# A change to a kernel

A Trainium2 kernel in raw Bass. Each change is traced through the code before it is run; then its result is given, and at the end why.

## The inputs

From the reference program:

~~~python
D_MODEL = 1024
BATCH = 1
SEQ = 256
DEPTH = 2
HEAD_DIM = 64
A_Q_HEADS = 8
A_KV_HEADS = 2
A_GROUP = A_Q_HEADS // A_KV_HEADS
WINDOW = 128
BLOCK = 128
ROPE_THETA = 500000.0
ROPE_DIM = HEAD_DIM // 4
A_WIDTH = A_Q_HEADS * HEAD_DIM
KV_WIDTH = A_KV_HEADS * HEAD_DIM
B_GROUPS = 8
B_GROUP_DIM = 64
B_WIDTH = B_GROUPS * B_GROUP_DIM
CHUNK = 128
EVEN_IN_WIDTH = A_WIDTH + 2 * KV_WIDTH + 2 * B_WIDTH
EVEN_MIX_WIDTH = A_WIDTH + B_WIDTH
POOL_WINDOWS = (2, 4, 8, 16)
POOL_GROUPS = len(POOL_WINDOWS)
POOL_WIDTH = D_MODEL
POOL_GROUP_DIM = POOL_WIDTH // POOL_GROUPS
MEM_LEN = 256
X_HEADS = 4
X_HEAD_DIM = D_MODEL // X_HEADS
N_EXPERTS = 16
N_EXPERT_GROUPS = 4
EXPERTS_PER_GROUP = N_EXPERTS // N_EXPERT_GROUPS
TOP_K = 2
D_EXPERT = D_MODEL // 2
ALPHA = (2.0 * DEPTH) ** 0.25
BETA = (8.0 * DEPTH) ** -0.25
LN_EPS = 1e-5
GRID_W = 64
CTX_LEN = 256
N_MIXERS = 3
Q_BLOCK = 128
ROPE_BASE = 10000.0
NORM_EPS = 1e-6
DIFF_DH = 64
DIFF_HEADS = D_MODEL // (2 * DIFF_DH)
def setup_inputs(seed=0):
    out = dict(first_inputs(seed))
    for name, value in second_inputs(seed + 1).items():
        if name != "x":
            out[name + "_2"] = value
    return out
def setup_inputs(seed=0):
    import zlib
    import numpy as np
    out = dict(_drawn_inputs(seed))
    spreads = {}
    factors = {'l0_sinks': 8.0,
     'l0_sgu_ln_b': 5.392,
     'ada_b_2': 3.25,
     'norm1_g_2': 8.0,
     'norm2_g_2': 6.848,
     'diff_q_norm_2': 8.0,
     'diff_k_norm_2': 8.0,
     'diff_lambda_q1_2': 64.0,
     'diff_lambda_k1_2': 64.0,
     'diff_lambda_q2_2': 8.0,
     'diff_lambda_k2_2': 8.0,
     'diff_subln_2': 8.0,
     'gqa_q_norm_2': 8.0,
     'gqa_k_norm_2': 8.0}
    for name, (base, spread) in spreads.items():
        noise = np.random.default_rng([zlib.crc32(name.encode()), seed]).standard_normal(out[name].shape)
        drawn = base * np.exp(spread * noise) if base else spread * noise
        out[name] = jnp.asarray(drawn.astype(out[name].dtype))
    for name, factor in factors.items():
        out[name] = (out[name] * factor).astype(out[name].dtype)
    return out
~~~

## The kernel

This version passes the check below. Parts that the changes do not touch are left out, as marked.

~~~python
from contextlib import ExitStack
import math
import numpy as np
import concourse.bass as bass
from concourse import mybir
F32 = mybir.dt.float32
F32R = mybir.dt.float32r
I32 = mybir.dt.int32
ACT = mybir.ActivationFunctionType
ALU = mybir.AluOpType
AXX = mybir.AxisListType.X
P = 128
TOK = 256
NT = TOK // P
D = 1024
KC = D // P
# ... lines 17 to 19 left out
F_EXPERT, N_EXP = 512, 16
# ... lines 21 to 61 left out
def landed(s):
    kinds = [kind for kind, _ in SEQUENCE[s % RAW:s + 1:RAW]]
# ... lines 64 to 76 left out
class Count:
# ... lines 78 to 82 left out
    def get(self, name):
        return self.n.get(name, 0)
    def add(self, name, k=1):
        self.n[name] = self.get(name) + k
    def at(self, name, offset=0):
        value = self.get(name) + offset
        return value if self.i is None else self.i * self.stride[name] + value
    def enter(self, i):
        self.i, self.entered = i, dict(self.n)
    def lo(self, n):
        return n + 1 if self.i is None else self.i * LOOP_TILES + n + 1
# ... lines 94 to 102 left out
def build(nc, A, out):
    ctx = ExitStack()
    with ctx:
# ... lines 106 to 117 left out
        X = sb("X", [P, NT, D])
# ... lines 119 to 128 left out
        PB = sb("PB", [P, 4, 512])
        PT = sb("PT", [P, 2, 4, TOK])
        PRM = sb("PRM", [P, 2, D])
        TAB = sb("TAB", [P, 512])
# ... lines 133 to 139 left out
        rw_hi = sb("rw_hi", [P, KC, N_EXP], F32R)
# ... lines 141 to 163 left out
        PS = ctx.enter_context(nc.psum_tensor("PS", [P, 8, 512], F32))
# ... lines 165 to 169 left out
        wb_full, wb_freed = sem("wb_full"), sem("wb_freed")
        y_freed = sem("y_freed")
# ... lines 172 to 185 left out
        prm_used = sem("prm_used")
        ada_used = sem("ada_used")
        mod_ready = sem("mod_ready")
        fill_freed = sem("fill_freed")
        head_copied, head_summed, head_root = sem("head_copied"), sem("head_summed"), sem("head_root")
        mod_out, mod_in = sem("mod_out"), sem("mod_in")
        input_landed, bias_landed = sem("input_landed"), sem("bias_landed")
        route_ready = sem("route_ready")
        moe_landed = [sem(f"moe_landed{i}") for i in range(MOE_RING)]
        expert_sems = ["used",
                       "made", "x_full", "x_ready",
                       "map_full", "map_ready",
                       "silu_done", "h_ready",
                       "ht_full", "ht_ready",
                       "o_hi", "o_ready",
                       "y_full"]
        gs = [{name: sem(f"l{layer}_{name}") for name in expert_sems} for layer in range(2)]
        result_ready = sem("result_ready")
        out_done = sem("out_done")
        PBf = PB[:, :, :].rearrange("p a b -> p (a b)")
        KTf = KT[:, :, :].rearrange("p a b -> p (a b)")
        Vf = V[:, :, :].rearrange("p a b -> p (a b)")
        PTf = PT[:, :, :, :].rearrange("p a b c -> p (a b c)")
        PRMf = PRM[:, :, :].rearrange("p a b -> p (a b)")
        rtf = rt[:, :, :, :].rearrange("p a b c -> p (a b c)")
        mod_sums = [PTf[:, 1024 * layer + 512:1024 * layer + 1024] for layer in range(2)]
        mod_staged = [QT[0:96, 0, layer * P:(layer + 1) * P] for layer in range(2)]
        mod_bank = PS[:, 7, :]
        QTf = QT[:, :, :].rearrange("p a b -> p (a b)")
# ... lines 215 to 220 stand in the diff
        XC = HC
        head_squares = [PB[:, j, :] for j in range(2)]
        head_rows = [PB[:, 2 + j, :] for j in range(2)]
        head_rstd = [PTf[:, j * 512:(j + 1) * 512] for j in range(2)]
        head_terms = [PTf[:, (2 + j) * 512:(3 + j) * 512] for j in range(2)]
        def q_column(kind, i, g):
            t, at = (i // 8, 2 * (i % 8) + g) if kind == "diff" else (i % 2, i // 2)
            return q_scale[:, t, at:at + 1]
        def q_bank(k_tiles):
            return head_bank(k_tiles, 0)
        def head_bank(j, what):
            return PS[:, 2 * (j % 2) + what, :]
        silu_buf = PBf[:, 0:512].rearrange("p (s t) -> p s t", s=2)
        he_buf = PBf[:, 512:1024].rearrange("p (s t) -> p s t", s=2)
        Hf = H[:, :, :].rearrange("p a b -> p (a b)")
        moe_extra = [Hf[:, 0:TILE], Hf[:, TILE:2 * TILE], Vf[:, 0:TILE], Vf[:, TILE:2 * TILE]]
        xe = [KTf[:, j * D:(j + 1) * D].rearrange("p (k s) -> p k s", s=P) for j in range(2)]
        hid_t = KTf[:, 2048:2560].rearrange("p (j s) -> p j s", s=P)
        onehot = PBf[:, 0:256].rearrange("p (t e s) -> p t e s", t=NT, e=2)
        onehot_t = PBf[:, 0:256].rearrange("p (t s) -> p t s", t=NT)
        hid_silu = PBf[:, 512:1024]
        hid = PBf[:, 1024:1536]
        slot_map = at_lo[:, 2:4, :]
        o_parts = [at_hi[:, 4 * j:4 * j + 4, :].rearrange("p a b -> p (a b)") for j in range(2)]
        Xk = X[:, :, :].rearrange("p t (c q i) -> p t c i q", c=4, i=2)
        all_xt = PTf.rearrange("p (k s) -> p k s", s=TOK)
        all_silu = QT[:, :, :].rearrange("p a b -> p (a b)")
        all_h = KTf[:, 0:2048]
        all_ht = KTf[:, 2048:4096].rearrange("p (e j s) -> p e j s", e=2, j=4)
# ... lines 250 to 304 left out
        for _, n, rows in mod_parts:
            loads.append((mod_sums[0][rows, :], bias[0, n]))
# ... lines 307 to 309 left out
        def _(sp):
            c = Count()
            def slot_wait(s):
# ... lines 313 to 315 left out
                elif s >= RAW:
# ... lines 317 to 320 left out
            def mods_until(end):
                while c.get("ada") < end:
# ... lines 323 to 325 left out
                    rows = ada[layer].rearrange("(i r) (g w) -> i (r g) w", r=32, g=4)
                    sp.dma_start(raw[:, s % RAW, 0:MOD_COLS], rows[i]).then_inc(raw_landed[s % RAW], 16)
                    c.add("ada")
            def load(pieces):
# ... lines 330 to 333 left out
                for dst, src in pieces(raw[:, slot, :]):
                    sp.dma_start(dst, src).then_inc(raw_landed[slot], 16)
# ... lines 336 to 349 left out
            def gated(gate, up, down, n_f, late):
# ... lines 351 to 374 left out
                if late is not None:
# ... lines 376 to 384 left out
            def moe(layer):
# ... lines 386 to 389 left out
                def load_expert(rows):
# ... lines 391 to 394 left out
                    elif MOE_RAW <= slot < MOE_EXTRA:
                        slot_wait(order_of(dense) + at - MOE_RAW)
                    elif MOE_EXTRA <= slot < 12:
# ... lines 398 to 401 left out
                    for j in range(2):
                        sp.dma_start(t[:, j * D:(j + 1) * D], rows[j]).then_inc(moe_landed[slot], 16)
# ... lines 404 to 435 left out
            sp.dma_start(X[:, :, :], A["x"][0].rearrange("(t p) d -> p t d", p=P)).then_inc(input_landed, 16)
            gemm(A["l0_w_in"], 0, D)
            for dst, src in loads[N_COLIN:]:
                sp.dma_start(dst, src, allow_slow_non_contiguous=True).then_inc(setup_landed, 16)
            for layer in range(2):
# ... lines 441 to 444 left out
                else:
                    cols512(A["l1_w_in"], 0)
                    modulation_columns(0)
                    sp.dma_start(HL, A["ctx_2"][0].rearrange("(t p) d -> p t d", p=P)).then_inc(x_landed, 16)
                    cols512(A["l1_w_in"], 512)
                    for _, n, rows in mod_parts:
                        sp.dma_start(mod_sums[1][rows, :], bias[1, n]).then_inc(bias_landed, 16)
# ... lines 452 to 481 left out
            sp.dma_start(out[0].rearrange("(t p) d -> p t d", p=P), X[:, :, :]).then_inc(out_done, 16)
# ... lines 483 to 485 left out
        def _(pool):
# ... lines 487 to 496 left out
            def lo_until(end, head=0):
                for _ in range(head):
                    lo()
                loops = (end - c.get("tile")) // LOOP_TILES
                with pool.Fori(0, loops) as i:
                    c.enter(i)
                    for _ in range(LOOP_TILES):
                        lo()
                    c.leave(loops)
                while c.get("tile") < end:
# ... lines 507 to 509 left out
        def _(pe):
            c = Count()
            def mods(end):
                if 0 == c.get("ada") < end:
                    pe.wait_ge(wb_freed, 7)
                while c.get("ada") < end:
# ... lines 516 to 520 left out
                                        raw[:, s % RAW, n * 512:(n + 1) * 512], start=a % MOD_TILES == 0, stop=a % MOD_TILES == MOD_TILES - 1)
                    ins.then_inc(ada_used, 1)
                    c.add("ada")
            def tile_wait():
                if c.get("tile") < MOE_AT[1]:
                    mods(ADA_USED[c.get("tile")])
                pe.wait_ge(lo_done, c.lo(c.get("tile")))
                slot = c.get("tile") % RING
                return w_hi[:, slot, :], w_lo[:, slot, :]
            def tile_end(ins):
                ins.then_inc(tile_used, 1)
                c.add("tile")
            def wb_wait():
                if c.get("wb") >= 3:
                    pe.wait_ge(wb_freed, c.at("wb", -2 if c.get("wb") < WB_FIRST else -3))
                bank = PS[:, wb_bank(c.get("wb")), :]
                c.add("wb")
                return bank
            def y_wait(pairs=1):
                if c.get("y") + pairs > 2:
                    pe.wait_ge(y_freed, c.get("y") + pairs - 2)
                at = c.get("y")
                c.add("y", pairs)
                return at % 2
            def parts(dst, s_hi, s_lo, m_hi, m_lo, first, last):
                pe.matmul(dst, s_hi, m_hi, start=first, stop=False)
                pe.matmul(dst, s_hi, m_lo, start=False, stop=False)
                return pe.matmul(dst, s_lo, m_hi, start=False, stop=last)
            def at_wait():
                pe.wait_ge(wb_freed, c.at("wb"))
# ... lines 551 to 565 stand in the diff
                x_hi, x_lo = ats[at]
                for group in range(groups):
                    pair = y_wait()
                    tiles = width * KC // TILE
                    for h in range(tiles):
                        hi, lo = tile_wait()
                        nk = KC // tiles
                        rows_apart = by_rows and group == groups - 1 and h == tiles - 1
                        order = [(kk, t) for t in range(NT) for kk in range(nk)] if rows_apart else \
                            [(kk, t) for kk in range(nk) for t in range(NT)]
                        for kk, t in order:
                            k = h * nk + kk
                            ins = parts(PS[:, 2 * pair + t, 0:width],
                                        x_hi[:, k, t * P:(t + 1) * P], x_lo[:, k, t * P:(t + 1) * P],
                                        hi[:, kk * width:(kk + 1) * width], lo[:, kk * width:(kk + 1) * width],
                                        k == 0, k == KC - 1)
                            if rows_apart and (kk, t) == (nk - 1, 0):
                                ins.then_inc(rows_full, 1)
                        tile_end(ins)
            def gemm_t(tiles, at=0, own_bank=None):
                x_hi, x_lo = ats[at]
                for _ in range(tiles):
                    bank = wb_wait() if own_bank is None else own_bank
                    hi, lo = tile_wait()
                    for m in range(2):
                        for k in range(KC):
                            w0 = k * 256 + m * P
                            ins = parts(bank[:, m * TOK:(m + 1) * TOK], hi[:, w0:w0 + P], lo[:, w0:w0 + P],
                                        x_hi[:, k, :], x_lo[:, k, :], k == 0, k == KC - 1)
                    tile_end(ins)
            def heads_t(k_tiles, q_tiles, wide, turned, at=0, odd=0):
                freed, free = c.get("wb"), c.get("y")
                def sums(j):
                    c.add("head")
                    if j == 0:
                        pe.wait_ge(y_freed, free)
# ... lines 602 to 623 left out
            def tables(wide):
                transpose_src()
                bank = wb_wait()
                for j in range(4):
                    src = TAB[:, j % 2 * 256 + j // 2 * P:j % 2 * 256 + j // 2 * P + P] if wide else PB[:, 0, j * P:(j + 1) * P]
                    ins = pe.transpose(bank[:, j * P:(j + 1) * P], src, ident[:, :])
                ins.then_inc(wb_full, 1)
                c.add("wb", 1 - wide)
            def gemm_late(groups):
                for _ in range(groups):
# ... lines 634 to 642 left out
            def gated(n_f, at=0, between=None, late=None, last=None, by_rows=False):
# ... lines 644 to 654 left out
                def dn(first, end):
# ... lines 656 to 662 left out
                    rows_apart = by_rows and end
                    for j, t in [(j, t) for t in range(NT) for j in range(2)] if rows_apart else \
# ... lines 665 to 667 left out
                        for n in range(2):
                            at = j * D + n * 512
                            ins = parts(PS[:, 2 * ((pair + n) % 2) + t, :], s_hi, s_lo, hi[:, at:at + 512],
                                        lo[:, at:at + 512], first and j == 0, end and j == 1)
# ... lines 672 to 682 left out
                if between is not None:
                    to_at(between, wait=False)
                with pe.Fori(0, loops) as i:
                    c.enter(i)
                    for _ in range(4):
                        step()
                    c.leave(loops)
                if late is not None:
                    gemm_late(late)
                for _ in range(1 + 4 * loops, steps):
                    step()
                if last is not None:
                    to_at(last, wait=False)
                dn(False, True)
            def attention(n, s_groups, scores, n_chunks, pv, fill=None, queries_last=False):
                pe.wait_ge(y_freed, c.get("y"))
# ... lines 699 to 711 left out
                def prob(i, _):
                    return PB[:, i % 4, :] if s_groups == 1 else PB[:, 2 * (i % 2), :]
                base = c.get("t")
                for it in range(n + 3):
# ... lines 716 to 726 left out
                    if fill is not None:
# ... lines 728 to 741 left out
            to_at(X)
# ... lines 743 to 750 left out
                pe.wait_ge(mod_in, 32 * (layer + 1))
                bank = wb_wait()
                pe.transpose(bank[:, 0:96], mod_staged[layer], ident[0:96, 0:96]).then_inc(wb_full, 1)
                c.add("wb", layer)
            def head_gains():
                bank = wb_wait()
                pe.transpose(bank[:, 0:G_COLS], gain_in[:, :], ident[0:G_COLS, 0:G_COLS]).then_inc(wb_full, 1)
                at_wait()
                bank = wb_wait()
                for wide in range(2):
                    ins = pe.matmul(bank[:, 2 * wide:2 * wide + 2], swap[wide][:, :], gains[:, 0, 2 * wide:2 * wide + 2],
                                    start=True, stop=True)
                ins.then_inc(wb_full, 1)
            def diff_attention(path):
                nk = TOK * (1 + path)
                def scores(i, m, bank):
                    t, h = divmod(i, 8)
                    r = slice(64 * m, 64 * m + 64)
                    return pe.matmul(bank[:, 0:nk], QT[r, h, t * P:(t + 1) * P], KT[r, h, 0:nk], start=True, stop=True)
                state = {}
                def pv(i):
                    h = i % 8
                    if h % 4 == 0:
                        state["bank"] = o_bank()
                    for kc in range(nk // P):
                        ins = pe.matmul(state["bank"][:, (h % 4) * P:(h % 4 + 1) * P], PT[:, i % 2, kc, 0:P],
                                        V[:, kc, h * P:(h + 1) * P], start=kc == 0, stop=kc == nk // P - 1)
                    if h % 4 == 3:
                        ins.then_inc(o_full, 1)
                attention(16, 2, scores, lambda i: nk // P, pv, queries_last=True)
# ... lines 781 to 788 stand in the diff
                at_wait()
                gemm(1)
                to_at(HC, wait=False)
                gemm(1)
                at_wait()
                gemm(1, at=1)
# ... lines 795 to 801 stand in the diff
                gated(F_FFN // P, between=V[:, 2:4, :], by_rows=True)
                heads_t(1, 0, 1, False, at=1, odd=1)
                gemm(1, 256, at=1)
            def cross(layer):
                if layer == 1:
                    to_at(H, wait=False)
                    mods(45)
                    at_wait()
                    gemm_t(4)
                gemm(2)
                mods((20, 52)[layer])
                to_at(X, wait=False)
                mods((21, 53)[layer])
                at_wait()
                gemm_t(4)
                def scores(i, _, bank):
                    h, t = divmod(i, 2)
                    for j in range(2):
                        ins = pe.matmul(bank[:, 0:TOK], QT[:, 2 * h + j, t * P:(t + 1) * P], KT[:, 2 * h + j, 0:TOK],
                                        start=j == 0, stop=j == 1)
                    return ins
                def pv(i):
                    h, t = divmod(i, 2)
                    if t == 0:
                        return
                    bank = o_bank()
                    for dc in range(2):
                        for kc in range(2):
                            at = h * 256 + dc * P
                            ins = pe.matmul(bank[:, dc * TOK:(dc + 1) * TOK], V[:, kc, at:at + P], PT[:, h % 2, kc, :],
                                            start=kc == 0, stop=kc == 1)
                    ins.then_inc(o_full, 1)
                attention(8, 1, scores, lambda i: 2, pv, lambda it: mods((23, 54)[layer] + min((it + 1) // 2, 4)))
                pe.wait_ge(y_freed, c.get("y"))
# ... lines 836 to 842 stand in the diff
                for k in range(KC):
                    ins = parts(bank[0:N_EXP, 0:TOK], rw_hi[:, k, :], rw_lo[:, k, :], at_hi[:, k, :], at_lo[:, k, :],
                                k == 0, k == KC - 1)
                ins.then_inc(wb_full, 1)
                transpose_src()
                bank = wb_wait()
                for t in range(NT):
# ... lines 850 to 855 stand in the diff
                for at, pairs in enumerate((((upto, 0),), ((ones, 0), (upto, 1)), ((ones, 0), (ones, 1)))):
                    for j, (w, t) in enumerate(pairs):
# ... lines 858 to 863 stand in the diff
                pe.wait_ge(wb_freed, c.get("wb"))
                pe.wait_ge(mod_ready, 3 * (layer + 1))
                if layer == 1:
                    assert c.get("wb") == WB_FIRST, c.get("wb")
                with pe.If(most <= SLOTS):
                    experts_gathered(layer, pair)
                with pe.Else():
                    experts_all(layer, pair)
            def expert_tiles(layer, at):
                tiles = []
                for m in (at, at + 1):
                    slot = m % MOE_RING
                    in_layer = len(range(slot, MOE_TILES, MOE_RING))
                    pe.wait_ge(moe_landed[slot], 32 * (layer * in_layer + m // MOE_RING + 1))
                    tiles.append(moe_slot(m, layer))
                return tiles
            def experts_gathered(layer, pair):
                g = gs[layer]
                def y_bank(n, t):
                    return PS[:, 2 * ((pair + n) % 2) + t, :]
                def gather(p):
                    pe.wait_ge(g["made"], p + 1)
                    if p >= 2:
                        pe.wait_ge(g["o_ready"], p - 1)
                    for k in range(KC):
                        for t in range(NT):
                            ins = pe.matmul(PS[:, 6 + k // 4, (k % 4) * P:(k % 4 + 1) * P], Xk[:, t, k // 2, k % 2, :],
                                            onehot_t[:, t, :], start=t == 0, stop=t == NT - 1)
                    ins.then_inc(g["x_full"], 1)
# ... lines 893 to 1016 left out
            for layer in range(2):
                if layer == 0:
# ... lines 1019 to 1031 left out
                    def scores(i, _, bank):
# ... lines 1033 to 1038 left out
                    def pv(i):
                        t, h = divmod(i, 8)
                        if h == 0:
                            state["bank"] = PS[:, 0, :]
                            if t:
                                pe.wait_ge(y_freed, c.get("y"))
# ... lines 1045 to 1059 left out
                    to_at(mem_rows, wait=False)
# ... lines 1061 to 1063 left out
                    pe.wait_ge(y_freed, c.get("y"))
# ... lines 1065 to 1079 left out
                else:
                    mods(34)
                    to_at(X, wait=False)
# ... lines 1083 to 1085 left out
                    gemm(1)
                    mods(36)
                    to_at(HL, wait=False)
                    gemm(1)
                    transpose_src()
                    pe.wait_ge(tab_landed, 16 * 6)
                    for j2 in range(4):
                        bank = wb_wait()
                        for j in (2 * j2, 2 * j2 + 1):
                            for s in range(NT):
                                ins = pe.matmul(bank[:, (j % 2) * TOK:(j % 2 + 1) * TOK], H[:, s, j * P:(j + 1) * P],
                                                BAND[:, s, j2, :], start=s == 0, stop=s == NT - 1)
                        ins.then_inc(wb_full, 1)
                    mods(38)
                    at_wait()
                    hi, lo = tile_wait()
                    for g in range(4):
                        bank = wb_wait()
                        for m in range(2):
                            for cc in range(2):
                                at = (2 * g + cc) * 256 + m * P
                                ins = parts(bank[:, m * TOK:(m + 1) * TOK], hi[:, at:at + P], lo[:, at:at + P],
                                            at_hi[:, 2 * g + cc, :], at_lo[:, 2 * g + cc, :], cc == 0, cc == 1)
                        if g < 3:
                            ins.then_inc(wb_full, 1)
                    tile_end(ins)
                    mods(40)
                    at_wait()
                gemm(2, at=1 - layer)
# ... lines 1115 to 1121 stand in the diff
            def scores(i, _, bank):
                h, t = divmod(i, 2)
                return pe.matmul(bank, QT[:, h, t * P:(t + 1) * P], KT[:, h // 4, :], start=True, stop=True)
            state = {}
            def pv(i):
                h, t = divmod(i, 2)
                if t == 0:
                    return
                if h % 2 == 0:
                    state["bank"] = o_bank()
                for kc in range(4):
                    ins = pe.matmul(state["bank"][:, (h % 2) * TOK:(h % 2 + 1) * TOK],
                                    V[:, kc, (h // 4) * P:(h // 4 + 1) * P], PT[:, h % 2, kc, :],
                                    start=kc == 0, stop=kc == 3)
                if h % 2 == 1:
                    ins.then_inc(o_full, 1)
# ... lines 1138 to 1144 stand in the diff
            c = Count()
            c.n["limit"] = MOE_AT[0]
            def split():
                n = c.get("split")
                i = c.i
                s = order_of(n)
                use = landed(s)
                act.wait_ge(raw_landed[s % RAW], use if i is None else i * (32 * LOOP_TILES // RAW) + use)
                if n >= RING:
                    used = n - RING + 1
                    act.wait_ge(tile_used, used if i is None else i * LOOP_TILES + used)
                for layer in range(2):
                    if i is None and 0 <= n - MOE_AT[layer] < RING:
                        act.wait_ge(gs[layer]["used"], MOE_TILES - 8)
                nc.scalar.activation(w_hi[:, n % RING, :], raw[:, s % RAW, :], ACT.Copy).then_inc(hi_done, 1)
                c.add("split")
            def ahead(more=RING):
                while c.get("split") < min(c.get("tile") + more, c.get("limit")):
                    split()
            def tiles(n):
                for _ in range(n):
                    c.add("tile")
                    ahead()
            def full():
                ahead()
                c.add("full")
                act.wait_ge(wb_full, c.get("full"))
            def bank():
                b = PS[:, wb_bank(c.get("wb")), :]
                c.add("wb")
                return b
            def prm():
# ... lines 1177 to 1180 left out
                for j, src in prm_loads[n]:
                    if isinstance(src, tuple):
                        for m, s in enumerate(src):
                            act.dma_start(PRM[:, 0, m * 512:(m + 1) * 512], rowb(s)).then_inc(prm_landed, 16)
                    else:
                        act.dma_start(PRM[:, j, :], src).then_inc(prm_landed, 16)
# ... lines 1187 to 1194 left out
            def hi_of(dst, src):
                nc.scalar.activation(dst, src, ACT.Copy).then_inc(hi_evac, 1)
            def to_at(affine=None, at=0):
                for t in range(NT):
                    for h in range(2):
                        dst = ats[at][0][:, 4 * h:4 * h + 4, t * P:(t + 1) * P]
                        if affine is not None and h:
                            full()
                            b = bank().rearrange("p (k t) -> p k t", k=4)
                            tmp = PBf[:, (2 * t + 1) * 512:(2 * t + 2) * 512].rearrange("p (k t) -> p k t", k=4)
                            for k in range(4):
                                ins = nc.scalar.activation(tmp[:, k, :], b[:, k, :], ACT.Identity, scale=affA[:, 4 + k:5 + k],
                                                           bias=affine[:, 4 + k:5 + k])
                            ins.then_inc(act_step, 1)
                            c.add("own")
                            act.wait_ge(act_step, 1 + c.get("own"))
                            hi_of(dst, tmp)
                        elif affine is not None:
                            ahead()
                            bank()
                            c.add("full")
                            c.add("aff")
                            act.wait_ge(aff_ready, c.get("aff"))
                            hi_of(dst, PBf[:, 2 * t * 512:(2 * t + 1) * 512].rearrange("p (k t) -> p k t", k=4))
                        else:
                            full()
                            hi_of(dst, bank().rearrange("p (k t) -> p k t", k=4))
# ... lines 1222 to 1224 left out
            def gated(n_f, between=None, late=None, last=None):
# ... lines 1226 to 1243 left out
                if between is not None:
                    between()
                with act.Fori(0, loops) as i:
                    c.enter(i)
                    before = c.get("split")
                    for _ in range(4):
# ... lines 1250 to 1253 left out
                if late is not None:
                    late()
                for _ in range(1 + 4 * loops, steps):
                    step()
                if last is not None:
# ... lines 1259 to 1261 left out
            def attention(n, s_groups, nk, kind, scale, o_at=None, evac=None, chunks=None, fill=None):
                def e(i):
# ... lines 1264 to 1267 left out
                    for g in range(s_groups):
# ... lines 1269 to 1275 left out
                        else:
                            ins = nc.scalar.activation(p, b[:, 0:w], ACT.Exp, bias=s[:, 0:1], accum_out=s[:, 1:2],
                                                       scale=scale if scale is not None else q_column(kind, i, g))
# ... lines 1279 to 1291 left out
                for it in range(n + 3):
# ... lines 1293 to 1302 left out
                    if fill is not None:
# ... lines 1304 to 1344 left out
            def rms(rows=X):
                for t in range(NT):
                    stat()
                    nc.scalar.activation(PTf[:, 0:D], rows[:, t, :], ACT.Square, accum_out=ms[:, t:t + 1]).then_inc(act_step, 1)
# ... lines 1349 to 1352 left out
            for dst, src in loads[:N_COLIN]:
                act.dma_start(dst, src, allow_slow_non_contiguous=True).then_inc(colin_landed, 16)
# ... lines 1355 to 1364 left out
            def mod_to_dram(layer):
                act.wait_ge(mod_ready, 3 * (layer + 1))
                for cnd, n, rows in mod_parts:
                    act.dma_start(mods_grid[cnd, layer, n], mod_sums[layer][rows, :]).then_inc(mod_out, 16)
# ... lines 1369 to 1455 left out
            for layer in range(2):
                if layer == 0:
# ... lines 1458 to 1466 left out
                    hi_of(rw_hi[:, :, :], rw[:, :, :])
# ... lines 1468 to 1492 left out
                else:
# ... lines 1494 to 1496 left out
                    rms(HL)
# ... lines 1498 to 1573 left out
        def _(dve):
# ... lines 1575 to 1582 left out
            def y_done(ins):
                ins.then_inc(y_freed, 1)
                c.add("y")
                dve.wait_ge(y_freed, c.get("y"))
# ... lines 1587 to 1596 left out
            def lo_of(dst, src, hi):
                return dve.tensor_tensor(dst, src, hi.bitcast(F32), ALU.subtract)
# ... lines 1599 to 1605 left out
            def ready(ins):
                ins.then_inc(src_ready, 1)
                c.add("src")
                dve.wait_ge(src_ready, c.get("src"))
# ... lines 1610 to 1614 left out
            def to_at(A8=None, B8=None, at=0):
                quarters = [(t, h) for t in range(NT) for h in range(2)]
                freed_before = c.get("wb")
                banks = []
                def scale(j):
                    h = quarters[j][1]
                    tmp = PBf[:, j * 512:(j + 1) * 512].rearrange("p (k t) -> p k t", k=4)
                    if A8 is not None and h == 1:
                        c.add("full")
                        bank()
                        banks.append(tmp)
                        return
                    full()
                    banks.append(bank().rearrange("p (k t) -> p k t", k=4))
                    if A8 is not None:
                        for i in range(4):
                            k = 4 * h + i
                            ins = dve.tensor_scalar(tmp[:, i, :], banks[j][:, i, :], A8[:, k:k + 1], B8[:, k:k + 1],
                                                    ALU.mult, ALU.add)
                        ins.then_inc(aff_ready, 1)
                        c.add("aff")
                        banks[j] = tmp
                def lo(j):
                    t, h = quarters[j]
                    sl = (slice(None), slice(4 * h, 4 * h + 4), slice(t * P, (t + 1) * P))
                    hi_wait()
                    lo_of(ats[at][1][sl], banks[j], ats[at][0][sl]).then_inc(wb_freed, 1)
                    dve.wait_ge(wb_freed, freed_before + j + 1)
                for j in range(len(quarters) + 1):
                    if j < len(quarters):
                        scale(j)
                    if j:
                        lo(j - 1)
            def prm_wait():
                n = c.get("prm")
                need = sum(sum(len(s) if isinstance(s, tuple) else 1 for _, s in prm_loads[j]) for j in range(n + 1))
                dve.wait_ge(prm_landed, 16 * need)
                c.add("prm")
            def rows_apart():
                c.add("rows")
                dve.wait_ge(rows_full, c.get("rows"))
            def residual_norm(per_pair, signal=True, between=None, banks_first=False, by_rows=False):
                first = c.get("y")
                def add(p, t):
                    x = X[:, t, p * 512:(p + 1) * 512]
# ... lines 1660 to 1664 left out
                def stats(p, t):
                    D1(dve.bn_stats(bn[:, t, p, :], X[:, t, p * 512:(p + 1) * 512]))
                def centre(t):
# ... lines 1668 to 1670 left out
                    D1(dve.scalar_tensor_tensor(X[:, t, :], X[:, t, :], hs[:, t, 0:1], PRM[:, 0, :], ALU.subtract, ALU.mult))
                def scale(t):
                    done()
                    D1(dve.reciprocal(mv[:, t, 1:2], mv[:, t, 0:1]))
                    (ready if signal else D1)(dve.scalar_tensor_tensor(X[:, t, :], X[:, t, :], mv[:, t, 1:2], PRM[:, 1, :],
# ... lines 1676 to 1693 left out
                if between is not None:
# ... lines 1695 to 1702 left out
                if between is None:
# ... lines 1704 to 1714 left out
            def residual_late():
                prm_wait()
                for p in range(2):
                    tiles(2)
                    part = slice(p * 512, (p + 1) * 512)
                    for t in range(NT):
                        gated_rows = QTf[:, (2 * p + t) * 512:(2 * p + t + 1) * 512]
                        freed(dve.tensor_tensor(gated_rows, bank(), PRM[:, 0, part], ALU.mult))
                        ins = dve.tensor_tensor(X[:, t, part], X[:, t, part], gated_rows, ALU.add)
# ... lines 1724 to 1728 left out
            def residual_gate(per_pair, to_rms=True, rows=X, scratch=PBf, by_rows=False):
# ... lines 1730 to 1733 left out
                for j in range(len(order) + 1):
                    if j < len(order):
# ... lines 1736 to 1738 left out
                        elif by_rows and per_pair and p == t == 1:
                            tiles(per_pair)
                        elif by_rows and not per_pair and t == 1 and p == 0:
                            c.add("tile")
                            dve.wait_ge(tile_used, c.get("tile"))
                        elif per_pair and p not in seen:
# ... lines 1745 to 1748 left out
                        if j == last_of_pair[p]:
                            ins.then_inc(y_freed, 1)
                            c.add("y")
                            gated_by[j] = (y_freed, c.get("y"))
# ... lines 1753 to 1756 left out
                    if j:
                        p, t = order[j - 1]
                        dve.wait_ge(*gated_by[j - 1])
                        x = rows[:, t, p * 512:(p + 1) * 512]
# ... lines 1761 to 1769 left out
            def rms_to_h(asked=False, rows=HL, src=X):
                if not asked:
                    for _ in range(NT):
                        ask(dve.tensor_copy(hs[:, 0, 0:1], hs[:, 0, 0:1]))
                for t in range(NT):
                    done()
                    D1(dve.reciprocal(mv[:, 0, 1:2], ms[:, 2 + t:3 + t]))
                    ready(dve.tensor_scalar(rows[:, t, :], src[:, t, :], mv[:, 0, 1:2], None, ALU.mult))
# ... lines 1778 to 1783 left out
            def y_to(dsts, width=512, per=2):
                pair = c.get("y")
                tiles(per)
                for t in range(NT):
                    ins = dve.tensor_copy(dsts[t], ybank(pair, t)[:, 0:width])
                    if t == NT - 1:
                        ins.then_inc(y_freed, 1)
# ... lines 1791 to 1794 left out
            def settled():
                dve.wait_ge(dve_step, c.get("step"))
                dve.wait_ge(stat_ready, c.get("ask"))
                dve.wait_ge(y_freed, c.get("y"))
            def head_norm(n, dh, at, gain, signal=False, first=0, nt=NT):
# ... lines 1800 to 1807 left out
                D1(dve.tensor_tensor(v, v, stats[2].unsqueeze(3).to_broadcast([P, nt, n, dh]), ALU.mult))
                for t in range(nt):
                    g = bc[:, gain:gain + dh].unsqueeze(1).to_broadcast([P, n, dh])
                    (ready if signal else D1)(dve.tensor_tensor(v[:, t, :, :], v[:, t, :, :], g, ALU.mult))
            def heads_t(k_dsts, q_dsts, gain, wide, turned):
                first, freed_before = c.get("head"), c.get("wb")
                for j, dst in enumerate(k_dsts + q_dsts):
# ... lines 1815 to 1825 left out
                    if turned:
                        terms = [term.rearrange("p (b t) -> p b t", b=2) for term in head_terms]
                        for part, src in ((0, b), (1, head_bank(j, 1).rearrange("p (b t) -> p b t", b=2))):
                            D1(dve.scalar_tensor_tensor(terms[part], src, gains[:, part, own:own + 1],
                                                        TAB[:, part * TOK:(part + 1) * TOK].unsqueeze(1).to_broadcast([P, 2, TOK]),
# ... lines 1831 to 1836 left out
                    elif j < len(k_dsts):
# ... lines 1838 to 1849 left out
            def tables(wide):
                if wide:
                    ready(dve.tensor_copy(hs[:, 0, 0:1], hs[:, 0, 0:1]))
                else:
                    for cs in range(2):
                        src = TAB[:, 0:256].rearrange("p (t c d) -> p t c d", t=NT, c=2)[:, :, cs, :]
                        (ready if cs else D1)(dve.tensor_copy(PB[:, 0, cs * 256:(cs + 1) * 256].rearrange("p (t m d) -> p t m d", t=NT, m=2),
                                                              src.unsqueeze(2).to_broadcast([P, NT, 2, 64])))
# ... lines 1858 to 1867 left out
            def gated(n_f, between=None, late=None, last=None, by_rows=False):
# ... lines 1869 to 1887 left out
                if between is not None:
                    between()
                with dve.Fori(0, loops) as i:
                    c.enter(i)
                    for _ in range(4):
                        step()
                    c.leave(loops)
                if late is not None:
                    late()
                for _ in range(1 + 4 * loops, steps):
                    step()
                if last is not None:
# ... lines 1900 to 1903 left out
            def attention(n, s_groups, nk, kind, scale, o_at, o_evac):
# ... lines 1905 to 1917 left out
                def m(i):
# ... lines 1919 to 1922 left out
                    for g in range(s_groups):
# ... lines 1924 to 1936 left out
                        else:
                            D1(dve.tensor_reduce(s[:, 3:4], b[:, 0:w], AXX, ALU.max))
                            ins = dve.tensor_scalar(s[:, 0:1], s[:, 3:4], scale if scale is not None else q_column(kind, i, g),
# ... lines 1940 to 1974 left out
            def o_split(dst_hi, dst_lo, k, own_bank=None):
                b = (ybank(c.get("y"), 0) if own_bank is None else own_bank).rearrange("p (k q) -> p k q", k=k)
# ... lines 1977 to 1983 left out
            D1(dve.tensor_copy(select[0:32, 0:P].rearrange("p (r g) -> p r g", g=4),
                               ident[0:32, 0:32].unsqueeze(2).to_broadcast([32, 32, 4])))
# ... lines 1986 to 1989 left out
            for _ in range(NT):
                ready(dve.tensor_copy(hs[:, 0, 0:1], hs[:, 0, 0:1]))
            to_at()
            for wide in range(2):
                quarter = (16, 32)[wide]
                dst = swap[wide][:, :].rearrange("p (a b q) -> p a b q", b=2, q=quarter)
                src = ident[:, :].rearrange("p (a b q) -> p a b q", b=2, q=quarter)
                for b in range(2):
                    D1(dve.tensor_copy(dst[:, :, b, :], src[:, :, 1 - b, :]))
# ... lines 1999 to 2003 left out
            def spread():
# ... lines 2005 to 2008 left out
                rep_c = bank()[:, 0:64].rearrange("p (c i) -> p i c", c=2).unsqueeze(3).to_broadcast([P, MOD_TILES, 2, 4])
                own_g = select[:, P:P + 4].unsqueeze(1).unsqueeze(1).to_broadcast([P, MOD_TILES, 2, 4])
# ... lines 2011 to 2034 left out
            def mod_sum(layer):
# ... lines 2036 to 2038 left out
                for n in range(3):
                    rows = slice(32 * n, 32 * n + 8)
                    dve.tensor_tensor(mod_sums[layer][rows, :], mod_sums[layer][rows, :], mod_bank[rows, :], ALU.add)\
                        .then_inc(mod_ready, 1)
            def diff_attention(path):
                nk = TOK * (1 + path)
                def o_evac(i):
# ... lines 2046 to 2050 left out
                    y_done(dve.tensor_tensor((HC, HL)[path][:, t, (h // 4) * 512:(h // 4 + 1) * 512].rearrange("p (h d) -> p h d", h=4),
                                             ybank(c.get("y"), 0).rearrange("p (h d) -> p h d", h=4),
                                             head_weights[:, own].unsqueeze(2).to_broadcast([P, 4, P]), ALU.mult))
                attention(16, 2, lambda i: nk, "diff", None, lambda i: i % 4 == 3, o_evac)
                dve.wait_ge(y_freed, c.get("y"))
                for t in range(NT):
                    head_norm(8, P, D * (1 - path), B_SUB, signal=True, first=t, nt=1)
            def context_and_latents():
# ... lines 2059 to 2079 left out
                residual_gate(2, rows=XC)
                a, b8 = affine_of(1, 0, 1)
                rms_to_h(asked=True, rows=HL, src=XC)
# ... lines 2083 to 2091 left out
                residual_gate(0, rows=XC, scratch=QTf)
                a, b8 = affine_of(1, 1, 0)
                rms_to_h(asked=True, rows=V[:, 2:4, :], src=XC)
# ... lines 2095 to 2102 left out
            def cross(layer):
                if layer == 1:
                    dve.wait_ge(x_landed, 48)
                    for _ in range(NT):
# ... lines 2107 to 2124 left out
            def rank_of(v, rank):
                g = v.shape[1]
                larger, equal = (PBf[:, j * 256:j * 256 + g * 16].rearrange("p (g j i) -> p g j i", j=4, i=4) for j in range(2))
                other, this = v.unsqueeze(2).to_broadcast([P, g, 4, 4]), v.unsqueeze(3).to_broadcast([P, g, 4, 4])
                before = bc[:, B_BEFORE:B_BEFORE + 16].rearrange("p (j i) -> p j i", j=4).unsqueeze(1).to_broadcast([P, g, 4, 4])
# ... lines 2130 to 2134 left out
            def router(layer):
# ... lines 2136 to 2145 left out
                freed(dve.tensor_tensor(R(1), b, small(0).to_broadcast([P, NT, N_EXP]), ALU.subtract))
# ... lines 2147 to 2151 left out
                D1(dve.tensor_tensor(R(1), R(1), small(0, 1).to_broadcast([P, NT, N_EXP]), ALU.mult))
                D1(dve.tensor_tensor(R(2), R(1), bc[:, B_RBIAS:B_RBIAS + N_EXP].unsqueeze(1).to_broadcast([P, NT, N_EXP]), ALU.add))
# ... lines 2154 to 2163 left out
                D1(dve.tensor_tensor(rank.rearrange("p (t g) e -> p t g e", t=NT), rank.rearrange("p (t g) e -> p t g e", t=NT),
                                     grank.unsqueeze(3).to_broadcast([P, NT, 4, 4]), ALU.mult))
# ... lines 2166 to 2168 left out
                ready(dve.tensor_tensor(R(11), R(4), small(0, 1).to_broadcast([P, NT, N_EXP]), ALU.mult))
# ... lines 2170 to 2177 left out
            def experts_gathered(layer):
                g = gs[layer]
                def made(p):
                    shape = [P, NT, 2, SLOTS]
                    dve.tensor_tensor(onehot, TAB[:, T_IOTA:T_IOTA + SLOTS].unsqueeze(1).unsqueeze(1).to_broadcast(shape),
                                      rt[:, 9, :, 2 * p:2 * p + 2].unsqueeze(3).to_broadcast(shape), ALU.is_equal)\
# ... lines 2184 to 2243 left out
            for layer in range(2):
                if layer == 1:
# ... lines 2246 to 2249 left out
                    rms_to_h(rows=HL, src=HL)
                    lambda_column()
                    to_at(a, b8, 1)
                if layer == 0:
# ... lines 2254 to 2270 left out
                    for g2 in range(2):
                        full()
                        freed(dve.tensor_tensor(WT[:, 4 * g2:4 * g2 + 4, :], bank().rearrange("p (g t) -> p g t", g=4),
                                          TAB[:, 256:384].unsqueeze(1).to_broadcast([P, 4, P]), ALU.mult))
                    hi_wait()
                    D1(lo_of(rw_lo[:, :, :], rw[:, :, :], rw_hi[:, :, :]))
                    for t in range(NT):
                        v = H[:, t, 0:640].rearrange("p (h d) -> p h d", h=10)
                        cos = trig[:, 2, t, :].unsqueeze(1).to_broadcast([P, 10, 8])
                        sin = trig[:, 3, t, :].unsqueeze(1).to_broadcast([P, 10, 8])
# ... lines 2281 to 2300 left out
                    for _ in range(NT):
# ... lines 2302 to 2311 left out
                    for t in range(NT):
# ... lines 2313 to 2316 left out
                        D1(dve.tensor_tensor(v, v, hs[:, 0, 0:8].unsqueeze(2).to_broadcast([P, 8, 64]), ALU.subtract))
# ... lines 2318 to 2322 left out
                        D1(dve.tensor_tensor(v, v, hs[:, 2, 0:8].unsqueeze(2).to_broadcast([P, 8, 64]), ALU.mult))
# ... lines 2324 to 2326 left out
                    for t in range(NT):
# ... lines 2328 to 2330 left out
                        freed(dve.tensor_tensor(sq, b, col[:, C_SGUB:C_SGUB + 8].unsqueeze(2).to_broadcast([P, 8, 64]), ALU.add))
# ... lines 2332 to 2431 left out
~~~

## The check

Each version is built for the chip and then run in the instruction-level simulator with its race detector on. The run must end, and the outputs must be finite and agree with the reference within bounds. A version can fail by a data race, a semaphore race, a deadlock, NaN or inf, wrong values, a read of memory that it has not written, or a refusal by the build. The simulator fills memory that was never written with NaN and refuses most reads of bytes that still belong to an earlier tile.

## Change 1, to the kernel above

~~~diff
--- before.py
+++ after.py
@@ -215,6 +215,8 @@
         ats = [(at_hi, at_lo), (at2_hi, at2_lo)]
         sgu_raw = KTf[:, 2048:3072].rearrange("p (g s) -> p g s", g=8)
         fill_bank = PS[:, 2, :]
+        rehearsed = rw_hi[:, :, :].rearrange("p k e -> p (k e)")
+        rehearsed_4 = rehearsed.unsqueeze(1).to_broadcast([P, 4, P])
         WT = QTf[:, 1024:2048].rearrange("p (g t) -> p g t", g=8)
         mem_rows = V[:, 2:4, :]
         HL, HC = H[:, :, 0:D], H[:, :, D:2 * D]
@@ -551,15 +553,30 @@
             def transpose_src(n=1):
                 c.add("src", n)
                 pe.wait_ge(src_ready, c.get("src"))
-            def to_at(src, wait=True):
+            def rehearse(n, bank=None):
+                if bank is not None:
+                    pe.wait_ge(y_freed, c.get("y"))
+                elif c.get("y") > 1:
+                    pe.wait_ge(y_freed, c.get("y") - 1)
+                at = 2 * (c.get("y") % 2) if bank is None else bank
+                for _ in range(n):
+                    pe.matmul(PS[:, at, :].rearrange("p (a b) -> p a b", b=P), rehearsed, rehearsed_4,
+                              start=True, stop=True)
+            def to_at(src, wait=True, idle={}, idle_bank=None):
                 for t in range(NT):
+                    if (t, "rows") in idle:
+                        rehearse(idle[t, "rows"], idle_bank)
                     transpose_src()
                     for h in range(2):
+                        if (t, h) in idle:
+                            rehearse(idle[t, h], idle_bank)
                         bank = wb_wait()
                         for j in range(4):
                             k = 4 * h + j
                             ins = pe.transpose(bank[:, j * P:(j + 1) * P], src[:, t, k * P:(k + 1) * P], ident[:, :])
                         ins.then_inc(wb_full, 1)
+                if "end" in idle:
+                    rehearse(idle["end"], idle_bank)
                 if wait:
                     at_wait()
             def gemm(groups, width=512, at=0, by_rows=False):
@@ -781,8 +798,9 @@
             def context_and_latents():
                 gemm(2, at=1)
                 heads_t(4, 0, 0, False, at=1)
-                to_at(HL, wait=False)
+                to_at(HL, wait=False, idle={(1, 0): 9, (1, 1): 9, "end": 5}, idle_bank=3)
                 columns(1)
+                rehearse(6, 3)
                 heads_t(0, 4, 0, False, at=1)
                 diff_attention(0)
                 pe.wait_ge(y_freed, c.get("y"))
@@ -795,7 +813,7 @@
                 tables(0)
                 gemm(1, at=1)
                 heads_t(4, 4, 0, True)
-                to_at(HL, wait=False)
+                to_at(HL, wait=False, idle={"end": 11}, idle_bank=3)
                 diff_attention(1)
                 gated(F_FFN // P, at=1, between=HL, late=2, last=HL)
                 at_wait()
@@ -836,7 +854,7 @@
                 gemm(2, by_rows=True)
             def moe(layer):
                 mods(MOD_TILES * layer + 31)
-                to_at(X, wait=False)
+                to_at(X, wait=False, idle={(1, "rows"): 9, (1, 1): 5})
                 mods(MOD_TILES * (layer + 1))
                 at_wait()
                 bank = wb_wait()
@@ -850,6 +868,7 @@
                     ins = pe.transpose(bank[:, t * N_EXP:(t + 1) * N_EXP], PBf[0:N_EXP, t * P:(t + 1) * P],
                                        ident[0:N_EXP, 0:N_EXP])
                 ins.then_inc(wb_full, 1)
+                rehearse(25)
                 transpose_src()
                 bank = wb_wait()
                 upto, ones = TAB[:, 256:384], TAB[:, 383:384].to_broadcast([P, P])
@@ -858,6 +877,7 @@
                         ins = pe.matmul(bank[:, at * N_EXP:(at + 1) * N_EXP], w, rt[:, 3, t, :], start=j == 0,
                                         stop=j == len(pairs) - 1)
                 ins.then_inc(wb_full, 1)
+                rehearse(7)
                 pe.wait_ge(route_ready, layer + 1)
                 most = pe.value_load(route[0:1, 0:1], min_val=0, max_val=TOK)
                 pair = y_wait(2)
@@ -1115,7 +1135,7 @@
                 cross(layer)
                 moe(layer)
             context_and_latents()
-            to_at(HL)
+            to_at(HL, idle={"end": 30})
             gemm(1, 256)
             tables(1)
             heads_t(1, 4, 1, True)
@@ -1138,7 +1158,7 @@
             attention(16, 1, scores, lambda i: 4, pv, queries_last=True)
             pe.wait_ge(y_freed, c.get("y"))
             gemm(2, by_rows=True)
-            to_at(HL)
+            to_at(HL, idle={(0, "rows"): 22, "end": 20})
             gated(F_FFN // P, by_rows=True)
         @block.scalar
         def _(act):
~~~

### Trace

1. The diff, in order.
- `rehearsed`: an SBUF view of `rw_hi` [P, 8, 16] as [P, 128], F32R. `rehearsed_4` repeats it as [P, 4, 128].
- `rehearse(n, bank)`: n matmuls into one whole PSUM bank, with a wait on `y_freed` and no increment.
- `to_at` gains `idle` and `idle_bank`, giving places before a row, before a half and at the end.
- `context_and_latents`: bank 3, counts 9, 9, 5, then 6 after `columns(1)`, then 11 after the turned heads.
- `moe`: counts 9, 5, 25 and 7 in the default bank.
- After `context_and_latents()`: 30. Final `to_at(HL)`: 22 and 20.

2. Are the operands legal? `rw_hi = sb("rw_hi", [P, KC, N_EXP], F32R)` has 8 * 16 = 128 columns, so the stationary is 128 x 128. The moving operand is 4 * 128 = 512 columns with a zero step in a free dimension. The passing code already gives PE a stepped-zero operand in `TAB[:, 383:384].to_broadcast([P, P])`. Both operands are F32R, as in `parts`' `s_hi, m_hi`. The output is `PS[:, at, :]` seen as [128, 4, 128] fp32, which is 2048 bytes. The Trainium skill's PSUM page allows a matmul one bank of 512 fp32, so this fills exactly one. Partitions come from dim 0 in all three. Legal.

3. Who writes `rw_hi` before the first rehearsal? ACT's `hi_of(rw_hi[:, :, :], rw[:, :, :])` runs in its layer 0 branch and increments `hi_evac`. DVE then does `hi_wait()` and `D1(lo_of(rw_lo...))`. The first rehearsal in program order is in `moe(0)`, at row 1 of `to_at(X, ...)`. PE has by then waited in `cross(0)`'s `at_wait()` on `wb_freed` from DVE's later quarters, and DVE had already waited on `hi_evac`. The chain ACT to DVE to PE covers the read. The printed lines show no second writer of `rw_hi`, and the router in layer 1 reads the same bytes. No unwritten read here.

4. The default bank. With y pairs taken, `rehearse` waits `y_freed >= y - 1` and writes bank `2 * (y % 2)`. `y_wait()` for the next pair waits `y + 1 - 2 = y - 1` and returns `y % 2`. Try y = 10: the wait is 9, so pairs 0 to 8 are freed. Pair 8 was the last in banks 0 and 1, and the rehearsal writes bank 0; pair 9 still sits in banks 2 and 3. For y = 1 no wait is made, and the bank is 2, unused by pair 0. The bank is the one the next gemm would take, under the same wait.

5. Can `y_freed` reach y - 1 by freeing the newer pair first? The callers in `moe` and at the final `to_at(HL)` follow `gemm(2, by_rows=True)`. In `residual_gate`, `elif by_rows and per_pair and p == t == 1: tiles(per_pair)` holds the second pair's row 1 until the last tile, and the increment comes at `j == last_of_pair[p]`. The `order` line is left out. The printed special waits put p = 1, t = 1 last, so pair p = 0 is freed first. The row order of `residual_norm` is left out too; `y_wait` gives `y_freed` the same meaning, a count of pairs freed in order. Closed as far as the printed lines go.

6. Could the rehearsals' `y_freed` waits deadlock? In `moe`, the (1, "rows") rehearsal needs the first of two pairs freed. DVE frees it while it adds the gemm output to X, needing only the gemm tiles, which PE has issued already. The 25 and 7 leave y unchanged, so their waits are already met. The bank 3 form waits for all y. In `context_and_latents`, `heads_t` already does `if j == 0: pe.wait_ge(y_freed, free)` with the same count before each such place. No cycle. The semaphore gains no increment, so no new increment can meet a wait.

7. Bank 3 and the heads. `head_bank(j, what)` is `PS[:, 2 * (j % 2) + what, :]`, so bank 3 is an odd j with `what` = 1. The printed DVE use of `what` = 1 is under `if turned:`. The first `heads_t(4, 0, 0, False, at=1)` is not turned, so rehearsals 9, 9 and 5 meet no reader there. The same holds for `rehearse(6, 3)`, before the unturned q heads.

8. The turned case is sharper: `heads_t(4, 4, 0, True)` has j = 7 reading bank 3 on DVE, and the 11 follow at "end". `y_freed` does not count head reads, so is anything else ordering them? Before "end" PE has passed four `wb_wait()` calls. Let wb = w at entry. `moe(1)` asserts `c.get("wb") == WB_FIRST`, so offset -3 applies now, and the fourth call, at w + 3, waits `wb_freed >= w`: every bank of the heads is freed. DVE reads `b` in part 0 and bank 3 in part 1 inside one loop, both as `D1`, so neither carries the `wb_freed` increment. The freeing instruction is in left-out lines 1831 to 1836, after that loop. On this evidence the bank 3 read precedes the freeing that PE has waited for.

9. `to_at(HL, idle={"end": 30})` follows `heads_t(1, 0, 1, False, at=1, odd=1)` and `gemm(1, 256, at=1)`. The gemm takes pair y - 1, so the rehearsal goes into the other pair, which the heads may have used. The four `wb_wait` calls again require all earlier `wb` banks freed, the head's included. DVE reads the sums before it scales and frees `b`. The gemm's own pair is not touched.

10. Does `start=True` damage an open group? The PSUM page says it clears the written bits over the whole bank and quadrants. At each place the gemm or head groups in the chosen bank have ended with `last` or `stop=True`, and `to_at`'s transposes use `wb` banks. In `moe` the open work before and after each rehearsal is in a `wb` bank or in `mod_bank`, which is bank 7, and the logits and ranks finish before theirs. The next work in the rehearsed bank begins with a start of its own, overwriting the products where it writes. Nobody reads them.

11. After the rehearsals, engines other than PE can enter the bank only after later PE work signals them, through semaphores such as `tile_used`, `wb_full`, `rows_full`, or the experts' or the attention's semaphores. That page states matmuls start and complete in program order, so a later PE signal covers the earlier rehearsals. `fill_bank` (bank 2) belongs to layer 0 before `moe`, and the intervening `gemm(2)` pairs already recycle that bank.

12. Weighing: the riskiest new access is the write of bank 3 after the turned heads, closed by the fourth `wb_wait()` needing `wb_freed >= w`. The remaining uncertainty is the unseen freeing line there and the unseen row orders. No printed line gives a race, a cycle or changed data, and the forecast is that the outputs stay as they were and the version passes.

Verdict before the run: it passes the check (chance of passing: 86 in 100).

### Result

The version passed the check. It also gave the right result on a Trainium2 chip.

## Why change 1 passed

A near version failed with a data race:

~~~text
PsumBankConflict: PSUM bank conflict (core 0): PE WRITE(PS) and the earlier Activation READ(PS) both use PSUM bank 0, partitions 0-31, and nothing orders them: the earlier instruction is Activation instruction #370 and engine PE is only synchronized with Activation instructions through #369.
Prior Instruction I-15290 : ACT Activation wait:S[wb_freed]>=111 out=[dt.float32@PT_set:[[2048, 128], [1, 512]]] in=[dt.float32@PS_set:[[4096, 128], [1, 512]], dt.float32@ms_set+4:[[6, 128], [1, 1]], 0.015625, 0] func=ActivationFunctionType.Sqrt  update:S[head_root]++1
[cut]
~~~

From that version to this one (the hunks that bear on the fault; one other is left out):

~~~diff
--- before.py
+++ after.py
@@ -554,16 +554,21 @@
                 c.add("src", n)
                 pe.wait_ge(src_ready, c.get("src"))
-            def rehearse(n):
-                if c.get("y") > 1:
+            def rehearse(n, bank=None):
+                if bank is not None:
+                    pe.wait_ge(y_freed, c.get("y"))
+                elif c.get("y") > 1:
                     pe.wait_ge(y_freed, c.get("y") - 1)
+                at = 2 * (c.get("y") % 2) if bank is None else bank
                 for _ in range(n):
-                    pe.matmul(PS[:, 2 * (c.get("y") % 2), :].rearrange("p (a b) -> p a b", b=P), rehearsed, rehearsed_4,
+                    pe.matmul(PS[:, at, :].rearrange("p (a b) -> p a b", b=P), rehearsed, rehearsed_4,
                               start=True, stop=True)
-            def to_at(src, wait=True, idle={}):
+            def to_at(src, wait=True, idle={}, idle_bank=None):
                 for t in range(NT):
-                    rehearse(idle.get((t, "rows"), 0))
+                    if (t, "rows") in idle:
+                        rehearse(idle[t, "rows"], idle_bank)
                     transpose_src()
                     for h in range(2):
-                        rehearse(idle.get((t, h), 0))
+                        if (t, h) in idle:
+                            rehearse(idle[t, h], idle_bank)
                         bank = wb_wait()
                         for j in range(4):
@@ -793,7 +799,7 @@
                 gemm(2, at=1)
                 heads_t(4, 0, 0, False, at=1)
-                to_at(HL, wait=False, idle={(1, 0): 9, (1, 1): 9, "end": 5})
+                to_at(HL, wait=False, idle={(1, 0): 9, (1, 1): 9, "end": 5}, idle_bank=3)
                 columns(1)
-                rehearse(6)
+                rehearse(6, 3)
                 heads_t(0, 4, 0, False, at=1)
                 diff_attention(0)
@@ -808,5 +814,5 @@
                 gemm(1, at=1)
                 heads_t(4, 4, 0, True)
-                to_at(HL, wait=False, idle={(1, 1): 6, "end": 11})
+                to_at(HL, wait=False, idle={"end": 11}, idle_bank=3)
                 diff_attention(1)
                 gated(F_FFN // P, at=1, between=HL, late=2, last=HL)
~~~

The riskiest places are the rehearsals right after `heads_t`, because the heads sum into the banks that rehearsals want: `head_bank` returns `PS[:, 2 * (j % 2) + what, :]`. With `what` = 0 that is bank 0 or 2. The default rehearsal bank, `2 * (c.get("y") % 2)`, is also 0 or 2, and its wait is on `y_freed`, which no printed line of the heads raises.

The near version used that default here, and PE wrote bank 0 with nothing to order the write after an ACT Sqrt that reads 512 columns of `PS` there and raises `head_root`. PE was ordered only up to ACT instruction #369; the reader is #370. The message does not name the PE call; the 9 at (1, 0) is likely, since only two `wb_wait` calls of that `to_at` precede it.

The passing lines give `idle_bank=3` and `rehearse(6, 3)`. The printed use of `what` = 1 is under `if turned:`, so no printed line reads bank 3 for the unturned heads, and `pe.wait_ge(y_freed, c.get("y"))` covers pairs there. After the turned heads the (1, 1) place is dropped and only "end" stays, behind four `wb_wait` calls; the last waits `wb_freed >= w`.

The rule, from the message, is that two engines' accesses to one PSUM bank and quadrant must be ordered; the Trainium skill's PSUM page agrees.

The trace in hindsight. The forecast was right. Steps 7 and 8 decided it: in the printed lines the heads read bank 3 only when turned, and the rehearsal there comes after the fourth `wb_wait()`. Step 9 is wrong in one clause: it has DVE read the head sums, but the message shows an ACT Sqrt that raises `head_root` reading them from `PS` into `PT`. Its conclusion stands, because the four `wb_wait` calls require the heads' banks to be freed. The trace never names ACT's Sqrt as a reader of the `what` = 0 banks, which is what the default bank would have met. Step 5 rested on left-out row orders, step 8 on the left-out freeing line, and step 11 on an unprinted life of `fill_bank`. The pass settles these doubts for the simulator's race check, and the chip run gave the right result.

To carry over. When filler matmuls are added to a PSUM bank, list every engine that reads that bank just before, and check that the semaphore waited on is raised after those reads, not only after another user's reads.
